# A change to a kernel

A Trainium2 kernel in Tile for eight cores. Each change is traced through the code before it is run; then its result is given, and at the end why.

## The inputs

From the reference program:

~~~python
D_MODEL = 1024
BATCH = 1
SEQ = 256
DEPTH = 2
N_MIXERS = 2
N_A_LAYERS = (DEPTH + 1) // 2
N_B_LAYERS = DEPTH // 2
EPS = 1e-6
D_FF = ((8 * D_MODEL // 3 + 127) // 128) * 128
A_DK = 128
A_DV = 128
A_HEADS = D_MODEL // A_DK
A_CONV = 4
A_CHUNK = 64
B_HD = 64
B_HEADS = D_MODEL // B_HD
B_KV_HEADS = 4
B_WINDOW = 128
B_BLOCK = 128
kernel_name = "hybrid_gdn_swa_sink_macaron"
_drawn_inputs = setup_float32
def setup_float32(seed: int = 0) -> dict:
    key = jax.random.key(0)
    ks = iter(jax.random.split(key, 32))
    f32 = jnp.float32
    nrm = lambda shape, scale: jax.random.normal(next(ks), shape, f32) * scale
    gain = lambda shape: 1.0 + 0.02 * jax.random.normal(next(ks), shape, f32)
    D = D_MODEL
    a_in_cols = 2 * A_HEADS * A_DK + 2 * A_HEADS * A_DV + 2 * A_HEADS
    b_in_cols = (B_HEADS + 2 * B_KV_HEADS) * B_HD
    dt = jnp.exp(jax.random.uniform(next(ks), (N_A_LAYERS, A_HEADS), f32, np.log(1e-3), np.log(1e-1)))
    return {
        "x": jax.random.normal(next(ks), (BATCH, SEQ, D), f32),
        "ffn1_norm": gain((DEPTH, D)),
        "ffn1_w_gu": nrm((DEPTH, D, 2 * D_FF), D ** -0.5),
        "ffn1_w_down": nrm((DEPTH, D_FF, D), D_FF ** -0.5),
        "mix_norm": gain((DEPTH, D)),
        "ffn2_norm": gain((DEPTH, D)),
        "ffn2_w_gu": nrm((DEPTH, D, 2 * D_FF), D ** -0.5),
        "ffn2_w_down": nrm((DEPTH, D_FF, D), D_FF ** -0.5),
        "a_w_in": nrm((N_A_LAYERS, D, a_in_cols), D ** -0.5),
        "a_w_conv": nrm((N_A_LAYERS, A_CONV, 2 * A_HEADS * A_DK + A_HEADS * A_DV), A_CONV ** -0.5),
        "a_A_log": jnp.log(jax.random.uniform(next(ks), (N_A_LAYERS, A_HEADS), f32, 1.0, 16.0)),
        "a_dt_bias": dt + jnp.log(-jnp.expm1(-dt)),
        "a_out_norm": gain((N_A_LAYERS, A_DV)),
        "a_w_out": nrm((N_A_LAYERS, A_HEADS * A_DV, D), (A_HEADS * A_DV) ** -0.5),
        "b_w_in": nrm((N_B_LAYERS, D, b_in_cols), D ** -0.5),
        "b_b_in": nrm((N_B_LAYERS, b_in_cols), 0.02),
        "b_sinks": nrm((N_B_LAYERS, B_HEADS), 1.0),
        "b_w_out": nrm((N_B_LAYERS, B_HEADS * B_HD, D), (B_HEADS * B_HD) ** -0.5),
        "b_b_out": nrm((N_B_LAYERS, D), 0.02),
        "final_norm": gain((D,)),
    }
def setup_float32(seed=0):
    import zlib
    import numpy as np
    out = dict(_drawn_inputs(seed))
    spreads = {}
    factors = {'ffn1_norm': 4.236,
     'mix_norm': 2.841,
     'ffn2_norm': 5.599,
     'a_out_norm': 5.77,
     'b_b_in': 18.434,
     'b_sinks': 28.48,
     'b_b_out': 28.976,
     'final_norm': 8.025}
    for name, (base, spread) in spreads.items():
        noise = np.random.default_rng([zlib.crc32(name.encode()), seed]).standard_normal(out[name].shape)
        drawn = base * np.exp(spread * noise) if base else spread * noise
        out[name] = __import__('jax').numpy.asarray(drawn.astype(out[name].dtype))
    for name, factor in factors.items():
        out[name] = (out[name] * factor).astype(out[name].dtype)
    return out
def setup_inputs():
    return {k: jnp.asarray(v).astype(jnp.bfloat16) for k, v in setup_float32(0).items()}
~~~

## The kernel

This version passes the check below. Parts that the changes do not touch are left out, as marked.

~~~python
import numpy as np
import concourse.bass as bass
import concourse.tile as tile
from concourse import mybir
BF = mybir.dt.bfloat16
F32 = mybir.dt.float32
AF = mybir.ActivationFunctionType
OP = mybir.AluOpType
AX = mybir.AxisListType
# ... lines 10 to 17 stand in the diff
        "ffn2_norm": (None, EIGHT),
        "ffn1_w_down": (None, EIGHT, None),
        "ffn2_w_down": (None, EIGHT, None),
        "a_w_out": (None, EIGHT, None),
# ... lines 22 to 27 left out
def _consts():
    i = np.arange(128)
    row, col = i[:, None], i[None, :]
    eye = (row == col).astype(np.float32)
# ... lines 32 to 38 stand in the diff
        0.5 * eye,
        ((row < col) & blk(16)).astype(np.float32),
        ((row > col) & blk(16)).astype(np.float32),
    ]
    for n in (16, 32, 64):
# ... lines 44 to 50 stand in the diff
    return f32, b16
def kernel(tc, ins, outs):
    nc = tc.nc
    out = outs[0]
# ... lines 55 to 58 left out
    V, A, T, P, S = nc.vector, nc.scalar, nc.tensor, nc.gpsimd, nc.sync
    with tc.sbuf_pool(name="const", bufs=1) as cp, \
            tc.sbuf_pool(name="work", bufs=2) as wp, \
            tc.psum_pool(name="ps", bufs=2) as pp:
        def ps(tag, shape=(128, 512), dt=F32, bufs=2):
            return pp.tile(list(shape), dt, tag=tag, name=tag, bufs=bufs)
        cnt = [0]
        def sb(shape, dt, name, bufs=2):
            return wp.tile(shape, dt, tag=name, name=name, bufs=bufs)
# ... lines 68 to 70 left out
        cb = cp.tile([128, cb_np.shape[1]], BF, name="cb")
        cf = cp.tile([128, cf_np.shape[1]], F32, name="cf")
        stack = cp.tile([28, 128], BF, name="stack")
        xown = cp.tile([128, 2, 128], BF, name="xown")
        wgu = {(l, f): cp.tile([128, 8, 2, 352], BF, name=f"wgu{l}{f}") for l in range(2) for f in (1, 2)}
        wd = {(l, f): cp.tile([128, 3, 1024], BF, name=f"wd{l}{f}") for l in range(2) for f in (1, 2)}
        wa = cp.tile([128, 8, 514], BF, name="wa")
# ... lines 78 to 88 left out
        def ld(out_, in_, eng=None):
            i = (eng or S).dma_start(out=out_, in_=in_)
            if gate[0] is not None:
# ... lines 92 to 103 left out
        def load_wa(s):
            ld(wa[:, :, s * 128:s * 128 + 128], asrc[:, :, bass.ds(pid * 128 + s * 1024, 128)])
        def load_ab():
            with nc.allow_non_contiguous_dma(reason="two gate columns"):
                for s in range(2):
                    ld(wa[:, :, 512 + s:513 + s], asrc[:, :, bass.ds(pid + 4096 + 8 * s, 1)])
        bws = ins["b_w_in"][0].rearrange("(c p) n -> p c n", p=128)
        A.dma_start(out=cb[:, 0:128], in_=cb_d[:, 0:128])
        A.dma_start(out=stack[0:8, :], in_=ins["ffn1_norm"][0:1, :].rearrange("l (c f) -> (l c) f", f=128))
        A.dma_start(out=xin[:, 0, :], in_=ins["x"][0, 0:128, :])
        A.dma_start(out=xin[:, 1, :], in_=ins["x"][0, 128:256, :])
        load_gu(0, 1, 0, 8)
        load_wd(0, 1)
        ld(stack[8:10, :], ins["mix_norm"][:, :])
        ld(xown[:], ins["x"][0].rearrange("(h p) f -> p h f", p=128)[:, :, bass.ds(pid * 128, 128)])
        ld(cb[:, 128:256], cb_d[:, 128:256])
        ld(stack[10:12, :], ins["ffn2_norm"][:, :])
        ld(stack[12:13, :], ins["ffn1_norm"][1:2, bass.ds(pid * 128, 128)])
        ld(stack[13:14, :], ins["b_b_out"][0:1, :])
        ld(stack[14:26, :], ins["a_w_conv"][0].rearrange("j (s f) -> (j s) f", s=3)[:, bass.ds(pid * 128, 128)])
        ld(stack[26:27, :], bsrc[:, bass.ds(pid * 128, 128)])
        ld(stack[27:28, 0:64], bsrc[:, bass.ds(kvo + 1024, 64)])
        ld(stack[27:28, 64:128], bsrc[:, bass.ds(kvo + 1024, 64)])
        load_wa(1)
        def load_plan(n):
            plan = {
                0: [lambda: ld(alog[:], ins["a_A_log"][0:1, :].to_broadcast([128, 1])),
                    lambda: ld(adt[:], ins["a_dt_bias"][0:1, :].to_broadcast([128, 1])),
                    load_ab, lambda: ld(cf[:], cf_d[:]), lambda: load_wa(0)],
                1: [lambda: ld(cb[:, 256:1152], cb_d[:, 256:1152]), lambda: load_wa(2)],
                2: [lambda: load_wa(3), lambda: ld(aon[:], ins["a_out_norm"][0:1, :].to_broadcast([128, 128]))],
# ... lines 135 to 142 left out
                10: [lambda: ld(bv[:], bsrc[:, bass.ds(kvo + 1280, 64)].to_broadcast([128, 64])),
                     lambda: ld(snk[:], ins["b_sinks"][0:1, :].to_broadcast([128, 2])),
                     lambda: ld(cb[:, 1152:1408], cb_d[:, 1152:1408])],
# ... lines 146 to 148 left out
                18: [lambda: ld(fnw[:], ins["final_norm"].rearrange("(o n) -> o n", o=1).to_broadcast([128, 1024]))],
# ... lines 150 to 153 left out
        def cbs(i):
            return cb[:, 128 * i:128 * i + 128]
        def cfs(i):
            return cf[:, 128 * i:128 * i + 128]
        eye, eyeh, dU, dL = (cbs(i) for i in range(4))
        offm = [cbs(4 + i) for i in range(3)]
        mskU, mskL, mprev, mcur = (cbs(i) for i in range(7, 11))
        eyef, upf = (cfs(i) for i in range(2))
        onesb = cp.tile([128, 1], BF, name="onesb")
        V.memset(onesb[:], 1.0)
# ... lines 164 to 169 left out
        cbuf = cp.tile([128, 3, 260], BF, name="cbuf")
        V.memset(cbuf[:, :, 0:3], 0.0)
        tabs = []
        def after(inst, prev):
            tc.add_manual_dep(inst.ins, prev.ins.name, mybir.DependencyInfo(mybir.DependencyClass.NoSync, mybir.DependencyReason.DATA), reason="one table set at a time")
        def act(**kw):
            i = A.activation(**kw)
            tabs.append(i)
            return i
        def preload(func):
            i = A.activation(out=warm[:], in_=warm[:], func=func)
# ... lines 181 to 183 left out
            tabs.append(i)
        wt = cp.tile([128, 28], F32, name="wt")
# ... lines 186 to 189 left out
        x32 = [cp.tile([128, 128], F32, name=f"x32_{h}") for h in range(2)]
        x32w = [cp.tile([128, 128], F32, name=f"x32w_{h}") for h in range(2)]
        for grp in (a2a_dst, ag_dst):
            for s_ in range(3):
                grp.append(grp[s_])
        shared = [t[:] for grp in (a2a_dst, ag_dst, st_dst) for pr_ in grp for t in pr_]
        WCOL = [8, 10, 12, 9, 11]
        with tc.collective(replica_groups=G8, shared_outs=shared, sems=6 * NSUB - 2) as cc:
            sems = list(cc.sems)
            nex = [0]
            def sent():
                gate[0] = cc.last_trigger.ins.name
                for f_ in load_plan(nex[0]):
                    f_()
                nex[0] += 1
            def a2a(src, s, h):
                sem = sems.pop(0)
                n = cc.remote_dma_broadcast_einops(a2a_dst[s][h][:], src[:], remote_sem=sem, rearrange="R p S t -> S p R t")
                cc.wait_inc(sem, n, acquire=[a2a_dst[s][h][:]])
                sent()
            def ag(src, s, h):
# ... lines 211 to 221 stand in the diff
            T.transpose(tp[:, 0:8], stack[0:8, :], eye[0:8, 0:8])
            V.tensor_copy(out=wt[:, 0:8], in_=tp[:, 0:8])
            for h in range(2):
                ss = sb([128, 1], F32, "ss0")
                junk = sb([128, 1024], BF, "src")
                A.activation(out=junk[:], in_=xin[:, h, :], func=AF.Square, accum_out=ss[:])
                m = sb([128, 1], F32, "rsm")
                V.tensor_scalar(out=m[:], in0=ss[:], scalar1=1.0 / 1024, scalar2=1e-6, op0=OP.mult, op1=OP.add)
                rs[h] = sb([128, 1], F32, "rsr")
                P.tensor_tensor(out=rs[h][:], in0=m[:], in1=mhalf[:, 0:1], op=OP.pow)
                t = sb([128, 8, 128], BF, "xT0")
                for q in range(2):
                    pt = ps("d", (128, 1024), BF)
                    for c in range(4):
                        T.transpose(pt[:, c * 128:(c + 1) * 128], xin[:, h, (4 * q + c) * 128:(4 * q + c + 1) * 128], eye)
# ... lines 237 to 251 stand in the diff
                m = sb([128, 1], F32, "rsm")
# ... lines 253 to 260 stand in the diff
                A.activation(out=rr[:], in_=pc[:, 0:128], func=AF.Copy)
                return rr
            def evac(src, pd, q):
                sf = src[:].rearrange("p a b -> p (a b)")
                A.activation(out=sf[:, q * 512:q * 512 + 256], in_=pd[:, 0:256], func=AF.Copy)
                V.tensor_copy(out=sf[:, q * 512 + 256:q * 512 + 512], in_=pd[:, 256:512])
# ... lines 267 to 272 stand in the diff
                pa, pb = ps("gu", bufs=3), ps("t" if s == 0 and h == 0 else "gu", bufs=2 if s == 0 and h == 0 else 3)
                parts = ((pa, 0, 256), (pb, 256, 352))
                sg = sb([128, 352], F32, "sg")
                hh = sb([128, 352], BF, "hh")
                hT = sb([128, 3, 128], BF, "hT")
                ph = ps("t", (128, 1024), BF)
# ... lines 279 to 283 left out
                def silu():
                    act(out=sg[:], in_=pg[:, 0:352], func=AF.Silu, scale=rs[h][:])
                def mul(i):
                    p_, c0, c1 = parts[i]
                    V.scalar_tensor_tensor(out=hh[:, c0:c1], in0=p_[:, 0:c1 - c0], scalar=rs[h][:], in1=sg[:, c0:c1], op0=OP.mult, op1=OP.mult)
                if s == 0:
# ... lines 290 to 293 left out
                    if h == 0:
                        pg1 = ps("gu", bufs=3)
                        for c in range(8):
                            T.matmul(pg1[:, 0:352], lhsT=xT[1][:, c, :], rhs=w[:, c, 0, :], start=c == 0, stop=c == 7)
                        pg_next.append(pg1)
                    for i in range(2):
                        for c in range(8):
                            u_mm(c, i)
# ... lines 302 to 310 stand in the diff
                            stat_col(s - 1, h)
                        g_mm(c)
                    silu()
# ... lines 314 to 320 stand in the diff
                    T.transpose(ph[:, k * 128:k * 128 + 128], hh[:, k * 128:k * 128 + 128], eye)
                V.tensor_copy(out=hT[:, 0:2, :].rearrange("p a b -> p (a b)"), in_=ph[:, 0:256])
                mul(1)
# ... lines 324 to 329 stand in the diff
                    for k in range(3):
                        n = 128 if k < 2 else 96
                        if last:
                            T.matmul(pd[:], lhsT=hT[0:n, k, :], rhs=d[0:n, k, q * 512:(q + 1) * 512],
                                     start=k == 0, stop=k == 2)
                            continue
                        for c in range(4):
                            c_ = q * 4 + c
                            T.matmul(pd[:, c * 128:(c + 1) * 128], lhsT=d[0:n, k, c_ * 128:(c_ + 1) * 128], rhs=hT[0:n, k, :],
                                     start=k == 0 and c == 0, stop=k == 2 and c == 3, skip_group_check=True)
                    evac(src, pd, q)
                a2a(src, s, h)
            def gamma(s, h, ident):
                pr = ps("t")
                for r in range(8):
                    T.matmul(pr[:, 0:128], lhsT=ident, rhs=a2a_dst[s][h][:, r, :], start=r == 0, stop=r == 7)
                wc = wt[:, WCOL[s]:WCOL[s] + 1]
                xs = sb([128, 128], BF, "xs")
                if s == 3:
                    V.scalar_tensor_tensor(out=xs[:], in0=pr[:, 0:128], scalar=wc, in1=x32w[h][:], op0=OP.mult, op1=OP.add)
                else:
                    V.scalar_tensor_tensor(out=xs[:], in0=pr[:, 0:128], scalar=wc, in1=x32w[h][:], op0=OP.mult, op1=OP.add)
                ag(xs, s, h)
# ... lines 353 to 367 stand in the diff
            Sst = cp.tile([128, 128], BF, name="Sst")
            def gdn_setup():
                for j in range(4):
                    for i in range(3):
                        V.tensor_scalar(out=diag[:, 3 * j + i, :], in0=eye, scalar1=wt[:, 14 + 3 * j + i:15 + 3 * j + i], scalar2=0.5, op0=OP.mult, op1=OP.mult)
                preload(AF.Exp)
                i = act(out=neA[:, 1:2], in_=alog[:], func=AF.Exp)
                after(i, tabs[0])
                V.tensor_scalar(out=neA[:, 0:1], in0=neA[:, 1:2], scalar1=-1.0, scalar2=None, op0=OP.mult)
                V.tensor_copy(out=dtc[:], in_=adt[:])
            def gdn(h):
# ... lines 379 to 413 stand in the diff
                                 rhs=diag[:, 3 * j + i, :], start=j == 0, stop=j == 3)
                    y = sb([128, 128], F32, "y")
                    act(out=y[:], in_=pcv[:, 0:128], func=AF.Tanh)
# ... lines 417 to 427 stand in the diff
                    V.tensor_scalar(out=ssq[:, c_], in0=ssq[:, c_], scalar1=1e-6, scalar2=None, op0=OP.add)
                    P.tensor_tensor(out=rqk[:, c_], in0=ssq[:, c_], in1=mhalf[:, 0:1], op=OP.pow)
# ... lines 430 to 448 stand in the diff
                    kd = sb([128, 1], F32, "kd")
                    act(out=kd[:], in_=Gc[:], func=AF.Exp, scale=-1.0, bias=glast[:])
# ... lines 451 to 478 stand in the diff
                    Q, QT, Z, ZT = QQ[:, 0, :], QQ[:, 1, :], ZZ[:, 0, :], ZZ[:, 1, :]
                    if lev > 0:
                        T.matmul(pn2[:, 0:128], lhsT=QT, rhs=Z, start=True, stop=True)
                        T.matmul(pn2[:, 128:256], lhsT=Z, rhs=QT, start=True, stop=True)
                    if lev < 3:
                        T.matmul(pn[:, 0:128], lhsT=QT, rhs=Q, start=True, stop=True)
                        T.matmul(pn[:, 128:256], lhsT=Q, rhs=QT, start=True, stop=True)
                        QQ = sb([128, 2, 128], BF, "QQ")
                        A.activation(out=QQ[:], in_=pn[:, 0:256].rearrange("p (a b) -> p a b", a=2), func=AF.Copy)
                    if lev > 0:
                        Z2 = sb([128, 2, 128], BF, "ZZ")
                        V.tensor_tensor(out=Z2[:], in0=pn2[:, 0:256].rearrange("p (a b) -> p a b", a=2), in1=ZZ[:], op=OP.add)
# ... lines 491 to 504 stand in the diff
                        V.scalar_tensor_tensor(out=AqT[:], in0=pqk[:, 0:128], scalar=128.0 ** -0.5, in1=DD[:, 0, :], op0=OP.mult, op1=OP.mult)
                for m in range(3):
                    pn, pn2 = ps("t"), ps("gu", bufs=3)
                    Z, ZT = ZZ[:, 0, :], ZZ[:, 1, :]
                    T.matmul(pn[:, 0:128], lhsT=offL[m][:], rhs=Z, start=True, stop=True)
                    T1 = sb([128, 128], BF, "T1")
                    A.activation(out=T1[:], in_=pn[:, 0:128], func=AF.Copy)
                    yield
# ... lines 513 to 517 left out
                    V.tensor_tensor(out=Z2[:].rearrange("p a b -> p (a b)")[:, 0:nz], in0=ZZ[:].rearrange("p a b -> p (a b)")[:, 0:nz],
                                    in1=pn2[:, 0:nz], op=OP.subtract)
                    ZZ = Z2
                    yield
                    if m == 0:
                        pz = ps("d")
                        for c in range(8):
                            T.matmul(pz[:, 0:128], lhsT=x_[:, c, :], rhs=wa[:, c, 384:512], start=c == 0, stop=c == 7)
                        zg = sb([128, 128], F32, "zg")
                        act(out=zg[:], in_=pz[:, 0:128], func=AF.Tanh, scale=hrs[:])
                        zgn = sb([128, 128], F32, "zgn")
                        V.scalar_tensor_tensor(out=zgn[:], in0=zg[:], scalar=1.0, in1=pz[:, 0:128], op0=OP.add, op1=OP.mult)
# ... lines 530 to 535 stand in the diff
                    T.matmul(pks[:, 0:128], lhsT=kT, rhs=Sst[:], start=True, stop=True)
                    neG = sb([128, 1], F32, "neG")
                    V.tensor_scalar(out=neG[:], in0=eG[:], scalar1=-1.0, scalar2=None, op0=OP.mult)
# ... lines 539 to 554 stand in the diff
                V.tensor_scalar(out=ro[:], in0=sso[:], scalar1=1.0 / 128, scalar2=1e-6, op0=OP.mult, op1=OP.add)
                ro2 = sb([128, 1], F32, "ro2")
                P.tensor_tensor(out=ro2[:], in0=ro[:], in1=mhalf[:, 0:1], op=OP.pow)
                zgs = sb([128, 128], F32, "zgs")
                V.tensor_scalar(out=zgs[:], in0=zgn[:], scalar1=hrs[:], scalar2=None, op0=OP.mult)
                yield
                og = sb([128, 128], BF, "og")
                V.scalar_tensor_tensor(out=og[:], in0=po[:, 0:128], scalar=ro2[:], in1=zgs[:], op0=OP.mult, op1=OP.mult)
                pt3 = ps("t", (128, 1024), BF)
                T.transpose(pt3[:, 0:128], og[:], eye)
                ogT = sb([128, 128], BF, "ogT")
# ... lines 566 to 577 stand in the diff
                    pd = ps("d")
                    for c in range(4):
                        k = q * 4 + c
                        T.matmul(pd[:, c * 128:(c + 1) * 128], lhsT=wo[:, k * 128:(k + 1) * 128], rhs=oT[:], start=True, stop=True)
# ... lines 582 to 584 left out
            kTs, vts = [], []
            def swa_setup():
                preload(AF.Exp)
                V.tensor_copy(out=wb[:, :, 192:256], in_=wb[:, :, 128:192])
# ... lines 589 to 602 stand in the diff
                                in1=rr[:].unsqueeze(1).to_broadcast([128, 2, 128]), op=OP.mult)
                A.activation(out=qk[:, 0, :], in_=tmp[:, 0, :], func=AF.Identity, bias=wt[:, 26:27])
                V.tensor_scalar(out=qk[:, 1, :], in0=tmp[:, 1, :], scalar1=wt[:, 27:28], scalar2=None, op0=OP.add)
                vt = sb([128, 64], BF, "vt")
                V.scalar_tensor_tensor(out=vt[:], in0=pv[:, 0:64], scalar=rs[h][:], in1=bv[:], op0=OP.mult, op1=OP.add)
                kTs.append(qk)
                vts.append(vt)
                yield
                blocks = [(0, mcur)] if h == 0 else [(0, mprev), (1, mcur)]
                nk = 128 * len(blocks)
                psc = [ps("gu", bufs=3), ps("d")]
                for hd in range(2):
                    b0 = 64 * hd
                    for bi, (blk, msk) in enumerate(blocks):
                        o_ = psc[hd][:, bi * 128:bi * 128 + 128]
                        T.matmul(o_, lhsT=qk[b0:b0 + 64, 0, :], rhs=kTs[blk][b0:b0 + 64, 1, :], start=True, stop=False)
                        T.matmul(o_, lhsT=eye, rhs=msk, start=False, stop=True)
# ... lines 620 to 623 left out
                for hd in range(2):
                    V.tensor_reduce(out=mx[:, hd:hd + 1], in_=psc[hd][:, 0:nk], axis=AX.X, op=OP.max)
                    V.tensor_scalar(out=nm[:, hd:hd + 1], in0=mx[:, hd:hd + 1], scalar1=snkf[:, hd:hd + 1], scalar2=-0.125, op0=OP.max, op1=OP.mult)
                    act(out=pe[:, hd, 0:nk], in_=psc[hd][:, 0:nk], func=AF.Exp, scale=0.125,
                                 bias=nm[:, hd:hd + 1], accum_out=sm[:, hd:hd + 1])
                es = sb([128, 2], F32, "es")
                V.scalar_tensor_tensor(out=es[:], in0=snkf[:], scalar=0.125, in1=nm[:], op0=OP.mult, op1=OP.add)
                act(out=es[:], in_=es[:], func=AF.Exp)
                V.tensor_tensor(out=sm[:], in0=sm[:], in1=es[:], op=OP.add)
# ... lines 633 to 637 left out
                yield
                pt4 = ps("t", (128, 1024), BF)
                for hd in range(2):
                    for bi in range(len(blocks)):
                        o_ = hd * nk + bi * 128
                        T.transpose(pt4[:, o_:o_ + 128], pn[:, hd, bi * 128:bi * 128 + 128], eye)
                pT = sb([128, 512], BF, "pT")
                V.tensor_copy(out=pT[:, 0:nk], in_=pt4[:, 0:nk])
                A.activation(out=pT[:, nk:2 * nk], in_=pt4[:, nk:2 * nk], func=AF.Copy)
                po = ps("t")
                for hd in range(2):
                    for bi, (blk, _m) in enumerate(blocks):
                        o_ = hd * nk + bi * 128
                        T.matmul(po[64 * hd:64 * hd + 64, 0:128], lhsT=vts[blk][:], rhs=pT[:, o_:o_ + 128],
                                 start=bi == 0, stop=bi == len(blocks) - 1)
                oT = sb([128, 128], BF, "oT")
                V.tensor_copy(out=oT[:], in_=po[:, 0:128])
                yield
                out_proj(wbo, oT, 4, h)
            def final(h):
                pr = ps("t")
                T.matmul(pr[:, 0:128], lhsT=x32[h][:], rhs=eyef, start=True, stop=False)
# ... lines 660 to 664 left out
            def final2(h):
# ... lines 666 to 668 left out
                A.activation(out=junk[:, 0:512], in_=g[:, 0:512], func=AF.Square, accum_out=sf[:, 0:1])
                V.scalar_tensor_tensor(out=junk[:, 512:1024], in0=g[:, 512:1024], scalar=1.0, in1=g[:, 512:1024],
                                       op0=OP.mult, op1=OP.mult, accum_out=sf[:, 1:2])
                st = sb([128, 1], F32, "st2")
                V.tensor_tensor(out=st[:], in0=sf[:, 0:1], in1=sf[:, 1:2], op=OP.add)
                m = sb([128, 1], F32, "rsm")
                V.tensor_scalar(out=m[:], in0=st[:], scalar1=1.0 / 1024, scalar2=1e-6, op0=OP.mult, op1=OP.add)
                rf = sb([128, 1], F32, "rf")
                P.tensor_tensor(out=rf[:], in0=m[:], in1=mhalf[:, 0:1], op=OP.pow)
                ot = sb([128, 1024], BF, "ot")
                V.scalar_tensor_tensor(out=ot[:], in0=g, scalar=rf[:], in1=fnw[:], op0=OP.mult, op1=OP.mult)
                S.dma_start(out=out[0, h * 128:(h + 1) * 128, :], in_=ot[:])
            prev = None
# ... lines 682 to 721 stand in the diff
            prev()
            final2(1)
~~~

## The check

Each version is built for the chip and then run in the instruction-level simulator with its race detector on. The run must end, and the outputs must be finite and agree with the reference within bounds. A version can fail by a data race, a semaphore race, a deadlock, NaN or inf, wrong values, a read of memory that it has not written, or a refusal by the build. The simulator fills memory that was never written with NaN and refuses most reads of bytes that still belong to an earlier tile. Tile gives a tile its slot at its first write; tiles of one tag take their slots in the order in which the code first writes them, while other ready work may be reordered; a deadlock over slots is found when the kernel is built. The race detector takes semaphore waits and drains, with what follows from them, as order. Queue order serves between TensorE's matmuls and transposes, except in the row-tile case below; on another engine it does not order a compute instruction's write after an earlier compute instruction's read, whatever the distance. It also counts as data races, when nothing orders them, two engines on one PSUM bank and 32-partition quadrant, reads included; two matmuls from different row tiles of one tiling mode into one bank and quadrant; and two Pool instructions in which different Q7 cores both read or both write the same 16 partitions, the cores being counted from each operand's start partition. A wait on an engine's compute instruction covers its earlier compute instructions. Most reads of SBUF or PSUM bytes last written under another tensor's name are refused, padding included.

## Change 1, to the kernel above

~~~diff
--- before.py
+++ after.py
@@ -10,8 +10,6 @@
 G8 = [list(range(8))]
 EIGHT = ("core_a", "core_b", "hbm")
 NEG = -1.0e30
-LAG_A = 5
-LAG_B = 3
 def input_shard_spec():
     return {
         "mix_norm": (None, EIGHT),
@@ -32,7 +30,7 @@
     upper = (row <= col).astype(np.float32)
     def blk(n):
         return (row // n == col // n)
-    f = [eye, upper]
+    f = [eye, upper, upper]
     f32 = np.concatenate(f, axis=1).astype(np.float32)
     b = [
         eye,
@@ -44,7 +42,7 @@
         off = blk(2 * n) & ~blk(n)
         b.append(((row > col) & off).astype(np.float32))
     b.append(np.where(row <= col, 0.0, NEG))
-    b.append(np.where(row > col, 0.0, NEG))
+    b.append(np.where(row > col, 0.0, -NEG))
     b.append(np.where(col > row, 0.0, NEG))
     b.append(np.where(col <= row, 0.0, NEG))
     b16 = np.concatenate(b, axis=1).astype(np.float32)
@@ -211,11 +209,13 @@
                 sem = sems.pop(0)
                 n = cc.remote_dma_broadcast_einops(ag_dst[s][h][:], src[:], remote_sem=sem, repeat="R p t -> S p R t")
                 cc.wait_inc(sem, n, acquire=[ag_dst[s][h][:]])
-                sent()
+                if s == 5:
+                    sent()
             def ag_stat(src, s, h):
                 sem = sems.pop(0)
                 n = cc.remote_dma_broadcast_einops(st_dst[s][h][:], src[:], remote_sem=sem, repeat="R p t -> S (R p) t")
                 cc.wait_inc(sem, n, acquire=[st_dst[s][h][:]])
+                sent()
             preload(AF.Silu)
             xT, rs = [None, None], [None, None]
             tp = ps("t", (128, 1024), BF)
@@ -237,15 +237,18 @@
                     V.tensor_tensor(out=t[:, 4 * q:4 * q + 4, :], in0=pt[:, 0:512].rearrange("p (c t) -> p c t", c=4),
                                     in1=wt[:, 4 * q:4 * q + 4].unsqueeze(2).to_broadcast([128, 4, 128]), op=OP.mult)
                 xT[h] = t
-            def late_small():
+            def late_small(part):
+                n0, n1 = ((8, 10), (10, 28))[part]
                 tp2 = ps("t", (128, 1024), BF)
-                T.transpose(tp2[:, 0:28], stack[:], eye[0:28, 0:28])
-                V.tensor_copy(out=wt[:, 8:28], in_=tp2[:, 8:28])
-                pt = ps("t", (128, 1024), BF)
-                for h in range(2):
-                    T.transpose(pt[:, h * 128:(h + 1) * 128], xown[:, h, :], eye)
-                    V.tensor_copy(out=x32[h][:], in_=pt[:, h * 128:(h + 1) * 128])
-                    V.tensor_scalar(out=x32w[h][:], in0=x32[h][:], scalar1=wt[:, 8:9], scalar2=None, op0=OP.mult)
+                T.transpose(tp2[:, 0:n1], stack[0:n1, :], eye[0:n1, 0:n1])
+                V.tensor_copy(out=wt[:, n0:n1], in_=tp2[:, n0:n1])
+                if part == 0:
+                    pt = ps("t", (128, 1024), BF)
+                    for h in range(2):
+                        T.transpose(pt[:, h * 128:(h + 1) * 128], xown[:, h, :], eye)
+                    for h in range(2):
+                        V.tensor_copy(out=x32[h][:], in_=pt[:, h * 128:(h + 1) * 128])
+                        V.tensor_scalar(out=x32w[h][:], in0=x32[h][:], scalar1=wt[:, 8:9], scalar2=None, op0=OP.mult)
             def stat_col(s, h):
                 pc = ps("c", bufs=1)
                 T.matmul(pc[:, 0:1], lhsT=st_dst[s][h][:], rhs=ones8[:, 0:1], start=True, stop=True)
@@ -253,8 +256,7 @@
                 V.tensor_scalar(out=m[:], in0=pc[:, 0:1], scalar1=1.0 / 1024, scalar2=1e-6, op0=OP.mult, op1=OP.add)
                 rs[h] = sb([128, 1], F32, "rsr")
                 P.tensor_tensor(out=rs[h][:], in0=m[:], in1=mhalf[:, 0:1], op=OP.pow)
-            def stat_row(s, h):
-                stat_col(s, h)
+            def rr_row(h):
                 pc = ps("c", bufs=1)
                 T.matmul(pc[:, 0:128], lhsT=rs[h][:].to_broadcast([128, 128]), rhs=eyef, start=True, stop=True)
                 rr = sb([128, 128], F32, "rr")
@@ -267,6 +269,7 @@
             pg_next = []
             def ffn_half(s, l, f, h, last, reduce_other):
                 w, d = wgu[l, f], wd[l, f]
+                stat = None
                 if s > 0:
                     xT[h] = ag_dst[s - 1][h]
                 pg = pg_next.pop() if s == 0 and h == 1 else ps("gu", bufs=3)
@@ -302,9 +305,8 @@
                         if i == 0:
                             mul(0)
                             if h == 1:
-                                reduce_other()
-                            else:
-                                late_small()
+                                late_small(0)
+                                stat = reduce_other()
                 else:
                     for c in range(8):
                         if c == 4 and s > 0:
@@ -314,7 +316,7 @@
                     for c in range(8):
                         u_mm(c, 0)
                     mul(0)
-                    reduce_other()
+                    stat = reduce_other()
                     for c in range(8):
                         u_mm(c, 1)
                 for k in range(2):
@@ -324,6 +326,10 @@
                 ph2 = ps("c", (128, 1024), BF, 1)
                 T.transpose(ph2[0:96, 0:128], hh[:, 256:352], eye)
                 A.activation(out=hT[0:96, 2, :], in_=ph2[0:96, 0:128], func=AF.Copy)
+                if stat:
+                    stat()
+                if s == 0 and h == 1:
+                    late_small(1)
                 src = sb([128, 8, 128], BF, "src")
                 for q in range(2):
                     pd = ps("d")
@@ -353,15 +359,17 @@
                 V.tensor_tensor(out=x32[h][:], in0=pr[:, 0:128], in1=x32[h][:], op=OP.add)
                 sq = sb([128, 128], BF, "sq")
                 A.activation(out=sq[:], in_=x32[h][:], func=AF.Square)
-                pst = ps("c", bufs=1)
-                T.matmul(pst[0:1, 0:128], lhsT=onesb[:], rhs=sq[:], start=True, stop=True)
-                st = sb([1, 128], F32, "st")
-                V.tensor_copy(out=st[:], in_=pst[0:1, 0:128])
-                ag_stat(st, s, h)
                 if s == 3:
                     V.tensor_scalar(out=x32[h][:], in0=x32[h][:], scalar1=wt[:, 13:14], scalar2=None, op0=OP.add)
                 if s < 4:
                     V.tensor_scalar(out=x32w[h][:], in0=x32[h][:], scalar1=wt[:, WCOL[s + 1]:WCOL[s + 1] + 1], scalar2=None, op0=OP.mult)
+                def stat():
+                    pst = ps("c", bufs=1)
+                    T.matmul(pst[0:1, 0:128], lhsT=onesb[:], rhs=sq[:], start=True, stop=True)
+                    st = sb([1, 128], F32, "st")
+                    V.tensor_copy(out=st[:], in_=pst[0:1, 0:128])
+                    ag_stat(st, s, h)
+                return stat
             diag = cp.tile([128, 12, 128], BF, name="diag")
             neA = cp.tile([128, 2], F32, name="neA")
             dtc = cp.tile([128, 1], F32, name="dtc")
@@ -379,35 +387,28 @@
                 def sb(shape, dt, name, bufs=None):
                     return wp.tile(shape, dt, tag=name + str(h), name=name, bufs=bufs or (2 if name in ("QQ", "ZZ", "y") else 1))
                 x_ = xT[h] = ag_dst[0][h]
-                rr = stat_row(0, h)
+                pq = {}
+                def proj(i, dst):
+                    for c in range(8):
+                        T.matmul(dst, lhsT=wa[:, c, i * 128:(i + 1) * 128], rhs=x_[:, c, :], start=c == 0, stop=c == 7)
+                    pq[i] = dst
+                proj(1, ps("gu", bufs=3)[:, 0:128])
+                stat_col(0, h)
                 hrs = sb([128, 1], F32, "hrs")
                 V.tensor_scalar(out=hrs[:], in0=rs[h][:], scalar1=0.5, scalar2=None, op0=OP.mult)
                 pab = ps("t")
                 for c in range(8):
                     T.matmul(pab[:, 0:2], lhsT=x_[:, c, :], rhs=wa[:, c, 512:514], start=c == 0, stop=c == 7)
-                pq = {}
-                for i in (1, 0, 2):
-                    pq[i] = ps("gu", bufs=3)
-                    for c in range(8):
-                        T.matmul(pq[i][:, 0:128], lhsT=wa[:, c, i * 128:(i + 1) * 128], rhs=x_[:, c, :], start=c == 0, stop=c == 7)
-                yield
-                tb = sb([128, 1], F32, "tb")
-                act(out=tb[:], in_=pab[:, 0:1], func=AF.Tanh, scale=hrs[:])
-                xg = sb([128, 1], F32, "xg")
-                V.tensor_scalar(out=xg[:], in0=pab[:, 1:2], scalar1=rs[h][:], scalar2=dtc[:], op0=OP.mult, op1=OP.add)
-                ab = sb([128, 1], F32, "ab")
-                V.scalar_tensor_tensor(out=ab[:], in0=xg[:], scalar=-1.0, in1=xg[:], op0=OP.mult, op1=OP.min)
-                act(out=ab[:], in_=ab[:], func=AF.Exp)
-                act(out=ab[:], in_=ab[:], func=AF.Ln, bias=1.0)
-                sp = sb([128, 1], F32, "sp")
-                V.scalar_tensor_tensor(out=sp[:], in0=xg[:], scalar=0.0, in1=ab[:], op0=OP.max, op1=OP.add)
-                gl = sb([128, 2], F32, "gl")
-                V.tensor_scalar(out=gl[:], in0=neA[:], scalar1=sp[:], scalar2=None, op0=OP.mult)
-                beta = sb([128, 1], F32, "beta")
-                V.tensor_scalar(out=beta[:], in0=tb[:], scalar1=0.5, scalar2=0.5, op0=OP.mult, op1=OP.add)
+                yield
+                pq02 = ps("gu", bufs=3)
+                proj(0, pq02[:, 0:128])
+                rr = rr_row(h)
+                yield
+                proj(2, pq02[:, 128:256])
+                yield
                 qkv = sb([128, 3, 128], BF, "qkv")
                 def conv(i):
-                    V.tensor_tensor(out=cbuf[:, i, 3 + 128 * h:131 + 128 * h], in0=pq[i][:, 0:128], in1=rr[:], op=OP.mult)
+                    V.tensor_tensor(out=cbuf[:, i, 3 + 128 * h:131 + 128 * h], in0=pq[i], in1=rr[:], op=OP.mult)
                     pcv = ps("d")
                     for j in range(4):
                         T.matmul(pcv[:, 0:128], lhsT=cbuf[:, i, 128 * h + j:128 * h + j + 128],
@@ -417,11 +418,36 @@
                     V.scalar_tensor_tensor(out=qkv[:, i, :], in0=y[:], scalar=1.0, in1=pcv[:, 0:128], op0=OP.add, op1=OP.mult)
                 conv(1)
                 yield
+                tb = sb([128, 1], F32, "tb")
+                act(out=tb[:], in_=pab[:, 0:1], func=AF.Tanh, scale=hrs[:])
+                xg = sb([128, 1], F32, "xg")
+                V.tensor_scalar(out=xg[:], in0=pab[:, 1:2], scalar1=rs[h][:], scalar2=dtc[:], op0=OP.mult, op1=OP.add)
+                nv = [sb([128, 1], F32, f"nv{i}") for i in range(9)]
+                nx, u, w1, y0, z0, e, y1, z1, sp = (t_[:] for t_ in nv)
+                V.scalar_tensor_tensor(out=nx, in0=xg[:], scalar=-1.0, in1=xg[:], op0=OP.mult, op1=OP.min)
+                act(out=u, in_=nx, func=AF.Exp)
+                V.tensor_scalar(out=y0, in0=u, scalar1=-0.25180461, scalar2=0.94056717, op0=OP.mult, op1=OP.add)
+                V.tensor_tensor(out=y0, in0=y0, in1=u, op=OP.mult)
+                act(out=e, in_=y0, func=AF.Exp, scale=-1.0)
+                V.tensor_scalar(out=w1, in0=u, scalar1=1.0, scalar2=None, op0=OP.add)
+                V.tensor_scalar(out=z0, in0=y0, scalar1=-1.0, scalar2=None, op0=OP.add)
+                V.scalar_tensor_tensor(out=y1, in0=e, scalar=w1, in1=z0, op0=OP.mult, op1=OP.add)
+                e2 = sb([128, 1], F32, "e2")
+                act(out=e2[:], in_=y1, func=AF.Exp, scale=-1.0)
+                V.tensor_scalar(out=z1, in0=y1, scalar1=-1.0, scalar2=None, op0=OP.add)
+                V.scalar_tensor_tensor(out=z1, in0=e2[:], scalar=w1, in1=z1, op0=OP.mult, op1=OP.add)
+                V.scalar_tensor_tensor(out=sp, in0=xg[:], scalar=0.0, in1=z1, op0=OP.max, op1=OP.add)
+                gl = sb([128, 1], F32, "gl")
+                V.tensor_tensor(out=gl[:], in0=sp, in1=neA[:, 0:1], op=OP.mult)
+                beta = sb([128, 1], F32, "beta")
+                V.tensor_scalar(out=beta[:], in0=tb[:], scalar1=0.5, scalar2=0.5, op0=OP.mult, op1=OP.add)
+                conv(0)
+                yield
                 ssq = sb([128, 2], F32, "ssq")
                 jk = sb([128, 2, 128], BF, "jk")
                 rqk = sb([128, 2], F32, "rqk")
-                qkn = sb([128, 3, 128], BF, "qkn")
-                qkT = sb([128, 3, 128], BF, "qkT")
+                qkn = sb([128, 4, 128], BF, "qkn")
+                qkT = sb([128, 4, 128], BF, "qkT")
                 def l2(i):
                     c_ = slice(i, i + 1)
                     V.scalar_tensor_tensor(out=jk[:, i, :], in0=qkv[:, i, :], scalar=1.0, in1=qkv[:, i, :], op0=OP.mult, op1=OP.mult, accum_out=ssq[:, c_])
@@ -430,19 +456,18 @@
                     V.tensor_scalar(out=qkn[:, i, :], in0=qkv[:, i, :], scalar1=rqk[:, c_], scalar2=None, op0=OP.mult)
                 l2(1)
                 V.tensor_scalar(out=qkn[:, 2, :], in0=qkv[:, 1, :], scalar1=rqk[:, 1:2], scalar2=beta[:], op0=OP.mult, op1=OP.mult)
+                conv(2)
+                yield
                 pG = ps("c", bufs=1)
-                T.matmul(pG[:, 0:128], lhsT=gl[:, 0:1].to_broadcast([128, 128]), rhs=upf, start=True, stop=True)
-                T.matmul(pG[:, 128:256], lhsT=gl[:, 1:2].to_broadcast([128, 128]), rhs=upf, start=True, stop=True)
-                T.matmul(pG[:, 256:257], lhsT=upf, rhs=gl[:, 0:1], start=True, stop=True)
-                Gc = sb([128, 1], F32, "Gc")
+                T.matmul(pG[:, 0:256], lhsT=eye, rhs=cb[:, 896:1152], start=True, stop=False, skip_group_check=True)
+                T.matmul(pG[:, 256:257], lhsT=upf, rhs=gl[:], start=False, stop=True, skip_group_check=True)
+                T.matmul(pG[:, 0:256], lhsT=gl[:].to_broadcast([128, 128]), rhs=cf[:, 128:384], start=False, stop=True, skip_group_check=True)
+                Gc, nGc = sb([128, 1], F32, "Gc"), sb([128, 1], F32, "nGc")
+                V.tensor_scalar(out=nGc[:], in0=pG[:, 256:257], scalar1=-1.0, scalar2=None, op0=OP.mult)
                 V.tensor_copy(out=Gc[:], in_=pG[:, 256:257])
-                dts = sb([128, 2, 128], F32, "dts")
-                V.scalar_tensor_tensor(out=dts[:, 0, :], in0=pG[:, 0:128], scalar=Gc[:], in1=mskU, op0=OP.subtract, op1=OP.add)
-                V.scalar_tensor_tensor(out=dts[:, 1, :], in0=pG[:, 128:256], scalar=Gc[:], in1=mskL, op0=OP.add, op1=OP.add)
                 DD = sb([128, 2, 128], F32, "DD")
-                act(out=DD[:], in_=dts[:], func=AF.Exp)
-                DM = sb([128, 2, 128], F32, "DM")
-                P.tensor_tensor(out=DM[:].rearrange("p a b -> p (a b)"), in0=DD[:].rearrange("p a b -> p (a b)"), in1=cb[:, 256:512], op=OP.mult)
+                act(out=DD[:, 0, :], in_=pG[:, 0:128], func=AF.Exp, bias=nGc[:])
+                act(out=DD[:, 1, :], in_=pG[:, 128:256], func=AF.Exp, scale=-1.0, bias=Gc[:])
                 if h == 0:
                     glast = sb([128, 1], F32, "glast")
                     V.tensor_copy(out=glast[:], in_=pG[:, 127:128])
@@ -451,28 +476,28 @@
                 else:
                     eG = sb([128, 1], F32, "eG")
                     act(out=eG[:], in_=Gc[:], func=AF.Exp)
-                    eGr = sb([128, 128], F32, "eGr")
-                    act(out=eGr[:], in_=pG[:, 0:128], func=AF.Exp)
-                yield
+                    eGs = sb([128, 1], F32, "eGs")
+                    V.tensor_scalar(out=eGs[:], in0=eG[:], scalar1=128.0 ** -0.5, scalar2=None, op0=OP.mult)
                 pt2 = ps("t", (128, 1024), BF)
                 T.transpose(pt2[:, 128:256], qkn[:, 1, :], eye)
                 T.transpose(pt2[:, 256:384], qkn[:, 2, :], eye)
                 V.tensor_copy(out=qkT[:, 1:3, :].rearrange("p a b -> p (a b)"), in_=pt2[:, 128:384])
+                yield
                 qT, kT, kbT = qkT[:, 0, :], qkT[:, 1, :], qkT[:, 2, :]
                 pk = ps("t")
                 T.matmul(pk[:, 0:128], lhsT=kbT, rhs=kT, start=True, stop=True)
                 T.matmul(pk[:, 128:256], lhsT=kT, rhs=kbT, start=True, stop=True)
+                NN = sb([128, 2, 128], BF, "NN")
+                V.tensor_tensor(out=NN[:], in0=pk[:, 0:256].rearrange("p (a b) -> p a b", a=2), in1=DD[:], op=OP.mult)
                 QQ = sb([128, 2, 128], BF, "QQ")
-                V.tensor_tensor(out=QQ[:], in0=pk[:, 0:256].rearrange("p (a b) -> p a b", a=2), in1=DM[:], op=OP.mult)
-                N_ = sb([128, 128], BF, "N_")
-                V.tensor_tensor(out=N_[:], in0=pk[:, 128:256], in1=DD[:, 1, :], op=OP.mult)
+                V.tensor_tensor(out=QQ[:].rearrange("p a b -> p (a b)"), in0=NN[:].rearrange("p a b -> p (a b)"), in1=cb[:, 256:512], op=OP.mult)
                 ZZ = sb([128, 2, 128], BF, "ZZ")
                 V.tensor_tensor(out=ZZ[:], in0=eye.unsqueeze(1).to_broadcast([128, 2, 128]), in1=QQ[:], op=OP.subtract)
                 yield
                 offL = []
                 for i in range(3):
                     o_ = sb([128, 128], BF, f"oL{i}")
-                    P.tensor_tensor(out=o_[:], in0=N_[:], in1=offm[i], op=OP.mult)
+                    P.tensor_tensor(out=o_[:], in0=NN[:, 1, :], in1=offm[i], op=OP.mult)
                     offL.append(o_)
                 for lev in range(4):
                     pn, pn2 = ps("t"), ps("gu", bufs=3)
@@ -491,14 +516,17 @@
                         ZZ = Z2
                     yield
                     if lev == 0:
-                        conv(0)
+                        l2(0)
+                        if h == 1:
+                            V.tensor_scalar(out=qkn[:, 3, :], in0=qkv[:, 0, :], scalar1=rqk[:, 0:1], scalar2=eGs[:], op0=OP.mult, op1=OP.mult)
                     if lev == 1:
-                        conv(2)
-                    if lev == 2:
-                        l2(0)
                         pt5 = ps("t", (128, 1024), BF)
                         T.transpose(pt5[:, 0:128], qkn[:, 0, :], eye)
                         V.tensor_copy(out=qT, in_=pt5[:, 0:128])
+                        if h == 1:
+                            T.transpose(pt5[:, 128:256], qkn[:, 3, :], eye)
+                            A.activation(out=qkT[:, 3, :], in_=pt5[:, 128:256], func=AF.Copy)
+                    if lev == 2:
                         pqk = ps("d")
                         T.matmul(pqk[:, 0:128], lhsT=kT, rhs=qT, start=True, stop=True)
                         AqT = sb([128, 128], BF, "AqT")
@@ -530,6 +558,8 @@
                         P.tensor_tensor(out=zgn[:], in0=zgn[:], in1=aon[:], op=OP.mult)
                 Z = ZZ[:, 0, :]
                 if h == 0:
+                    kdec = sb([128, 128], BF, "kdec")
+                    V.tensor_scalar(out=kdec[:], in0=qkn[:, 1, :], scalar1=kd[:], scalar2=None, op0=OP.mult)
                     r_ap = qkv[:, 2, :]
                 else:
                     pks = ps("t")
@@ -539,16 +569,20 @@
                     r_ = sb([128, 128], BF, "r_")
                     V.scalar_tensor_tensor(out=r_[:], in0=pks[:, 0:128], scalar=neG[:], in1=qkv[:, 2, :], op0=OP.mult, op1=OP.add)
                     r_ap = r_[:]
+                    yield
                 py = ps("t")
                 T.matmul(py[:, 0:128], lhsT=Z, rhs=r_ap, start=True, stop=True)
                 vn = sb([128, 128], BF, "vn")
                 V.tensor_scalar(out=vn[:], in0=py[:, 0:128], scalar1=beta[:], scalar2=None, op0=OP.mult)
+                yield
                 po = ps("gu", bufs=3)
-                T.matmul(po[:, 0:128], lhsT=AqT[:], rhs=vn[:], start=True, stop=h == 0)
                 if h == 1:
-                    qe = sb([128, 128], BF, "qe")
-                    V.scalar_tensor_tensor(out=qe[:], in0=eGr[:], scalar=128.0 ** -0.5, in1=qT, op0=OP.mult, op1=OP.mult)
-                    T.matmul(po[:, 0:128], lhsT=qe[:], rhs=Sst[:], start=False, stop=True)
+                    T.matmul(po[:, 0:128], lhsT=qkT[:, 3, :], rhs=Sst[:], start=True, stop=False)
+                T.matmul(po[:, 0:128], lhsT=AqT[:], rhs=vn[:], start=h == 0, stop=True)
+                if h == 0:
+                    pS = ps("t")
+                    T.matmul(pS[:, 0:128], lhsT=kdec[:], rhs=vn[:], start=True, stop=True)
+                    A.activation(out=Sst[:], in_=pS[:, 0:128], func=AF.Copy)
                 sso = sb([128, 1], F32, "sso")
                 A.activation(out=jk[:, 0, :], in_=po[:, 0:128], func=AF.Square, accum_out=sso[:])
                 ro = sb([128, 1], F32, "ro")
@@ -566,12 +600,6 @@
                 V.tensor_copy(out=ogT[:], in_=pt3[:, 0:128])
                 yield
                 out_proj(wao, ogT, 1, h)
-                if h == 0:
-                    kdec = sb([128, 128], BF, "kdec")
-                    V.tensor_scalar(out=kdec[:], in0=qkn[:, 1, :], scalar1=kd[:], scalar2=None, op0=OP.mult)
-                    pS = ps("t")
-                    T.matmul(pS[:, 0:128], lhsT=kdec[:], rhs=vn[:], start=True, stop=True)
-                    V.tensor_copy(out=Sst[:], in_=pS[:, 0:128])
             def out_proj(wo, oT, s, h):
                 src = sb([128, 8, 128], BF, "src")
                 for q in range(2):
@@ -589,14 +617,17 @@
                 V.tensor_scalar(out=snkf[:], in0=snk[:], scalar1=8.0, scalar2=None, op0=OP.mult)
             def swa(h):
                 x_ = xT[h] = ag_dst[3][h]
-                rr = stat_row(3, h)
                 pq = ps("gu", bufs=3)
                 for i in range(2):
                     for c in range(8):
                         T.matmul(pq[:, i * 128:(i + 1) * 128], lhsT=wb[:, c, i * 128:(i + 1) * 128], rhs=x_[:, c, :], start=c == 0, stop=c == 7)
+                    if i == 0:
+                        stat_col(3, h)
+                yield
                 pv = ps("gu", bufs=3)
                 for c in range(8):
                     T.matmul(pv[:, 0:64], lhsT=x_[:, c, :], rhs=wb[:, c, 256:320], start=c == 0, stop=c == 7)
+                rr = rr_row(h)
                 qk = sb([128, 2, 128], BF, "qkb")
                 tmp = sb([128, 2, 128], F32, "qkt")
                 V.tensor_tensor(out=tmp[:], in0=pq[:, 0:256].rearrange("p (a b) -> p a b", a=2),
@@ -682,40 +713,46 @@
             def run_ffn(s, l, f, last=False):
                 nonlocal prev
                 def red1():
-                    if prev:
-                        prev()
+                    return prev() if prev else None
                 with tc.manual_schedule(engines={mybir.EngineType.PE, mybir.EngineType.Pool}):
                     ffn_half(s, l, f, 0, last, red1)
                     ffn_half(s, l, f, 1, last, lambda: final(0) if last else gamma(s, 0, eyeh))
                 prev = (lambda: final(1)) if last else (lambda: gamma(s, 1, eyeh))
-            def run_mix(s, fn, setup, lag):
+            def run_mix(s, fn, setup, pre, lag, gap):
                 nonlocal prev
-                g0, g1 = fn(0), fn(1)
-                setup()
-                n0 = n1 = 0
-                done0 = done1 = False
-                while not (done0 and done1):
-                    if not done0:
-                        done0 = next(g0, "end") == "end"
-                        n0 += 1
-                        if n0 == 1:
-                            prev()
-                            prev = None
-                        if done0:
-                            gamma_at = n1
-                    if (n0 > lag or done0) and not done1:
-                        done1 = next(g1, "end") == "end"
-                        n1 += 1
-                    if done0 and n1 >= 2 and gamma_at is not None:
-                        gamma(s, 0, eye)
-                        gamma_at = None
+                g = [fn(0), fn(1)]
+                n = [0, 0]
+                done = [False, False]
+                todo = []
+                def step(h):
+                    done[h] = next(g[h], "end") == "end"
+                    n[h] += 1
+                    for t_ in list(todo):
+                        if t_[0] == h and (n[h] >= t_[1] or done[h]):
+                            todo.remove(t_)
+                            more = t_[2]()
+                            if more:
+                                if done[h]:
+                                    more()
+                                else:
+                                    todo.append((h, n[h] + 2, more))
+                with tc.manual_schedule(engines={mybir.EngineType.PE, mybir.EngineType.Pool}):
+                    setup()
+                    todo.append((0, pre, prev))
+                    while not (done[0] and done[1]):
+                        if not done[0]:
+                            step(0)
+                            if done[0]:
+                                todo.append((1, n[1] + gap, lambda: gamma(s, 0, eye)))
+                        if (n[0] >= lag or done[0]) and not done[1]:
+                            step(1)
                 prev = lambda: gamma(s, 1, eye)
             run_ffn(0, 0, 1)
-            run_mix(1, gdn, gdn_setup, LAG_A)
+            run_mix(1, gdn, gdn_setup, 3, 7, 4)
             preload(AF.Silu)
             run_ffn(2, 0, 2)
             run_ffn(3, 1, 1)
-            run_mix(4, swa, swa_setup, LAG_B)
+            run_mix(4, swa, swa_setup, 1, 3, 2)
             preload(AF.Silu)
             run_ffn(5, 1, 2, True)
             final2(0)
~~~

### Trace

1. The diff, hunk by hunk.
 - `LAG_A` and `LAG_B` go.
 - `f` gains a second `upper`, so `cf` is 384 fp32 columns wide; the `mskL` mask becomes `-NEG` (+1e30).
 - `ag` calls `sent()` only for `s == 5`; `ag_stat` now calls it.
 - `late_small(part)` splits the write of `wt` into columns 8:10 and 10:28; PSUM tag "t".
 - `stat_row` becomes `rr_row`, tag "c".
 - `ffn_half` keeps `stat` and calls it after `ph2`; `late_small(0)` runs before `reduce_other()` in half 1 of stage 0, `late_small(1)` after `ph2`.
 - `gamma` returns `stat` instead of sending the statistic itself.
 - `gdn`: projections share `pq02`, softplus uses Newton steps, masks are added by matmul in `pG`, `NN` replaces `N_`/`DM`, `qkn`/`qkT` get a fourth plane, `Sst` is written earlier.
 - `swa`: `stat_col` and `rr_row` are separate.
 - `run_mix`: a `todo` list and a manual schedule.

2. Constants. `cf` takes its width from `cf_np.shape[1]`, presumably 384 now, and `ld(cf[:], cf_d[:])` covers it. Blocks of `cb`: eye 0, half eye 1, two at 2 and 3, offsets 4 to 6, then masks 7 to 10. Columns 896:1152 are blocks 7 and 8, `mskU` and `mskL`. They arrive by plan 1, `cb[:, 256:1152]`. The slice is right.

3. `sent()` counts. Plan 0 follows `a2a(0,0)`. Plan 1 formerly followed `ag(0,0)` and now follows `ag_stat(0,0)`, which `stat()` calls before `a2a(src, 0, 1)` gives plan 2. In the mixer, plan 3 (the statistic of gamma(0,1)) comes a few steps after it did. Plan entries 3 to 9 are left out, so which buffers they fill cannot be compared with the later point. The number of calls is unchanged, one per gamma.

4. `pG`. Does the masked bank give the right exponents? The first matmul starts with eye times masks over 0:256, clearing the bank's bits. The matmul to column 256 without start finds that bit clear and overwrites, as the Trainium skill's PSUM page states. The third adds the cumulative sum to 0:256, whose bits are set. Plane 0 is exp(G_col + mskU − G_row), masked entries at −1e30 give 0. Plane 1 is exp(−(G_col + 1e30) + G_row), masked to 0; unmasked it is G_row − G_col, as before. `glast` reads column 127, where row <= 127 holds on every row, so the mask there is 0. The values hold.

5. `QQ = NN * cb[:, 256:512]`: `NN` plane 0 times `dU`, plane 1 times `dL`; previously `DD` was multiplied first. The product is the same up to bf16 rounding. `offL` reads `NN[:, 1, :]`, both operands in SBUF, legal for Pool.

6. Softplus. With u in (0,1], y0 = u(0.9406 − 0.2518u), and each Newton step y + w1·e^{−y} − 1 approaches ln(1+u). At u=1, y0=0.689, near 0.693. Writers precede readers: `u`, `y0`, `e`, `w1`, `z0`, `y1`, `e2`, `z1`, `sp`. The first `y0` write happens before its in-place multiply. Closed.

7. `Sst` and `kdec`. Half 0 writes `Sst` after `vn`; half 1 reads it in `pks` and `po`. Lag 7 puts half 1 behind, but is the trace order right? Half 0's steps: 1 after projection 1, 2, 3, 4 after conv(1), 5, 6, 7 after `pt2`, 8 after `ZZ`, then 9 onwards through the levels. Half 1 first steps when n[0] reaches 7, so it stays six steps behind, and has one extra yield after `r_`. The state write comes first.

8. `qkT[:, 3, :]` and `eGs` are written only for h == 1 and read only for h == 1. `eGs` is made after `eG` in the `else` branch, before level 0. `qT` is written at level 1 and read at level 2. Closed.

9. Slots of "t" with two buffers early in half 0: `pab` stays from step 1 until its reads after step 4. `prev()` at n[0]=3 takes the other slot for `pr`, read at once by the Vector engine. `pq[1]` and `pq02` hold two of three "gu" slots. Nothing asks for a slot whose release comes later in the same order.

10. `late_small`. Does every reader of `wt` come after its new writer? Part 0: `T.transpose(tp2[:, 0:10], stack[0:10, :], ...)` then `V.tensor_copy(out=wt[:, 8:10], ...)`. The call order in stage 0, half 1, trip i=0 is `mul(0)`, `late_small(0)`, `stat = reduce_other()`. Here `reduce_other` is `lambda: ... gamma(s, 0, eyeh)`, so gamma(0, 0) runs on the spot; only its inner `stat` is deferred.

11. Inside gamma(0,0): `wc = wt[:, WCOL[0]:...]` is column 8, written by part 0. `x32[h]` and `x32w[h]` are written by part 0 too. Then, before `def stat()`, `if s < 4:` runs `V.tensor_scalar(out=x32w[h][:], in0=x32[h][:], scalar1=wt[:, WCOL[s + 1]:WCOL[s + 1] + 1], ...)`. With `WCOL = [8, 10, 12, 9, 11]`, s + 1 = 1 gives column 10.

12. Who wrote column 10? `wt[:, 0:8]` came from `tp`, `wt[:, 8:10]` from part 0. Columns 10:28 come from part 1, called under `if s == 0 and h == 1: late_small(1)`, after `u_mm(c, 1)`, the transposes, `ph2` and `stat()`. In traced order the read precedes the write, so the dependency is write after read: the copy waits for the reader, never the other way. Formerly `late_small()` in half 0 filled 8:28 before any gamma. Lines 186 to 189, just after the `wt` tile, are left out; no printed line writes column 10 earlier.

13. Consequence. `x32w[0]` for stage 1 is scaled by 128 unwritten per-partition scalars, which hold NaN in the simulator. gamma(1,0) would carry it into `xs` and broadcast it. gamma(0,1) comes in the mixer, after part 1, and is sound; only half 0 is hit.

14. `swa`: `stat_col(3, h)` writes `rs[h]` before `rr_row` and before `vt`. No fault.

15. Weighing. The read of `wt[:, 10:11]` before its only printed write happens on every schedule, early, in the first FFN stage. The forecast is a read of never-written memory; NaN is the nearest alternative label, since the same bytes would then spread as NaN. No race or deadlock found would come before it.

Verdict before the run: it reads memory that it has not written, or goes out of bounds (chance of passing: 4 in 100).

### Result

The version read memory that it had not written, or went out of bounds.

~~~text
concourse.bass_interp.WorkerFailure: Worker process crashed during simulation: 1 (exit code 1), 2 (exit code 1), 4 (exit code 1), 5 (exit code 1), 6 (exit code 1), 8 (exit code 1)
Worker 1 raised RuntimeError: Attempt to read data for sbuf tensor wt_159 (id: 34) accessed memory that's uninitialized
(The other workers' errors are in this exception's `raised`, and on stderr.)
~~~

## Trying a fix

Steps 10 to 12 hold. The uninitialized tensor `wt_159` is `wt`, and the unwritten read is column 10, `WCOL[1]`, in `gamma(0, 0)`. Part 0 can supply it. Ending part 0 at 12 takes rows 10 and 11 from the `ffn2_norm` load and keeps the split.

~~~diff
--- before.py
+++ after.py
@@ -239,5 +239,5 @@
                 xT[h] = t
             def late_small(part):
-                n0, n1 = ((8, 10), (10, 28))[part]
+                n0, n1 = ((8, 12), (12, 28))[part]
                 tp2 = ps("t", (128, 1024), BF)
                 T.transpose(tp2[:, 0:n1], stack[0:n1, :], eye[0:n1, 0:n1])
~~~

Part 0 now transposes `stack[0:12, :]` and writes columns 8 to 11 before `gamma(0, 0)` reads 8 and 10. Part 1 writes 12 to 27 before the mixer reads 14 onwards. No tile, slot or instruction is added. The risk lies in what the early stop hid: the masked sums in `pG`, the Newton softplus, and the interleaved halves under the manual schedule. The printed order shows no fault in them. Chance of passing: 83 in 100.

The patched version passed the check.

The run confirms that part 0, widened to columns 8 to 11, writes `wt` column 10 before `gamma(0, 0)` reads it; the patched version was not run on a chip. This cures the fault and keeps the split, the deferred `stat` and the rest of the change. It gives up a little of the split: part 0 now also waits for the `ffn2_norm` load.

## Why change 1 failed

Tile takes dependencies from the traced order of accesses, so a copy traced after its reader waits for that reader and never supplies it. The rule comes from step 12 and the code. Before the change, `late_small()` in half 0 filled columns 8 to 27 ahead of any gamma.

On a chip, `x32w[0]` for stage 1 would be scaled by whatever SBUF held, giving wrong results without an error (not run).

The trace in hindsight. Steps 10 to 12 decided it, and recounted they hold.

Step 13 was overtaken where it lets NaN travel on through gamma(1,0): the message shows the read itself refused, so nothing propagated in the simulator. Step 7 holds: half 1 takes its first step in the same pass as half 0's seventh. The failing run does not test that order, but the patched version leaves `gdn` and `run_mix` as they are, and it passed.

The refused read of `wt` fits step 12's doubt over the left-out lines after the tile: nothing there supplied column 10. Step 3 could not compare plan entries 3 to 9, which are left out; the passing run shows no fault in their later point.

To carry over. When a change splits one setup write into parts or moves a part later, list each read of each part's columns, reads on behalf of a later stage included, and check that the part is written earlier in traced order.
